# A change to a kernel

A Trainium2 kernel in raw Bass. Each change is traced through the code before it is run; then its result is given, and at the end why.

## The inputs

From the reference program:

~~~python
D_MODEL = 1024
BATCH = 1
SEQ = 1024
DEPTH = 2
DEC_BATCH = 8
DEC_SEQ = 4
PAST_LEN = 256
PAGE_SIZE = 128
HEAD_DIM = 64
RET_HEADS = 6
RET_WIDTH = RET_HEADS * HEAD_DIM
SB_HEADS = 6
SB_WIDTH = SB_HEADS * HEAD_DIM
CONV_WIDTH = 256
CONV_K = 31
MIX_WIDTH = RET_WIDTH + SB_WIDTH + CONV_WIDTH
IN_WIDTH = 4 * RET_WIDTH + 4 * SB_WIDTH + 3 * CONV_WIDTH
RET_CHUNK = 128
SB_BLOCK = 128
SB_BIAS_INIT = -5.0
ROPE_BASE = 10000.0
EPS = 1e-6
kernel_name = 'hybrid_retention_stickbreak_conformer_step'
_drawn_inputs = setup_inputs
def setup_inputs(seed: int = 0) -> dict:
    key = jax.random.key(seed)
    ks = jax.random.split(key, 20)
    n_pages = PAST_LEN // PAGE_SIZE
    n_used = DEC_BATCH * n_pages
    n_pool = n_used + n_used // 4
    f32 = jnp.float32
    nrm = lambda k, s: jax.random.normal(k, s, f32)
    page_table = jax.random.permutation(ks[0], n_pool)[:n_used].reshape(DEC_BATCH, n_pages).astype(jnp.int32)
    return {
        'x_prompt': nrm(ks[1], (BATCH, SEQ, D_MODEL)),
        'x_sample': nrm(ks[2], (DEC_BATCH, DEC_SEQ, D_MODEL)),
        'state_ret': nrm(ks[3], (DEPTH, DEC_BATCH, RET_HEADS, HEAD_DIM, HEAD_DIM)),
        'cache_k': nrm(ks[4], (DEPTH, n_pool, PAGE_SIZE, SB_HEADS, HEAD_DIM)),
        'cache_v': nrm(ks[5], (DEPTH, n_pool, PAGE_SIZE, SB_HEADS, HEAD_DIM)),
        'state_conv': 0.5 * nrm(ks[6], (DEPTH, DEC_BATCH, CONV_K - 1, CONV_WIDTH)),
        'page_table': page_table,
        'norm_pre': 1.0 + 0.05 * nrm(ks[7], (DEPTH, D_MODEL)),
        'w_in': nrm(ks[8], (DEPTH, D_MODEL, IN_WIDTH)) * D_MODEL ** -0.5,
        'ret_gn_w': 1.0 + 0.05 * nrm(ks[9], (DEPTH, RET_WIDTH)),
        'sb_bias': SB_BIAS_INIT + 0.1 * nrm(ks[17], (DEPTH, SB_HEADS)),
        'conv_dw_w': nrm(ks[10], (DEPTH, CONV_K, CONV_WIDTH)) * CONV_K ** -0.5,
        'conv_dw_b': 0.01 * nrm(ks[11], (DEPTH, CONV_WIDTH)),
        'conv_ln_w': 1.0 + 0.05 * nrm(ks[12], (DEPTH, CONV_WIDTH)),
        'conv_ln_b': 0.01 * nrm(ks[13], (DEPTH, CONV_WIDTH)),
        'conv_pw_w': nrm(ks[14], (DEPTH, CONV_WIDTH, CONV_WIDTH)) * CONV_WIDTH ** -0.5,
        'w_out': nrm(ks[15], (DEPTH, MIX_WIDTH, D_MODEL)) * MIX_WIDTH ** -0.5,
        'norm_post': 1.0 + 0.05 * nrm(ks[16], (DEPTH, D_MODEL)),
    }
def setup_inputs(seed=0):
    import zlib
    import numpy as np
    out = dict(_drawn_inputs(seed))
    spreads = {}
    factors = {'sb_bias': 8.0, 'conv_dw_b': 5.37, 'conv_ln_b': 8.0}
    for name, (base, spread) in spreads.items():
        noise = np.random.default_rng([zlib.crc32(name.encode()), seed]).standard_normal(out[name].shape)
        drawn = base * np.exp(spread * noise) if base else spread * noise
        out[name] = __import__('jax').numpy.asarray(drawn.astype(out[name].dtype))
    for name, factor in factors.items():
        out[name] = (out[name] * factor).astype(out[name].dtype)
    return out
~~~

## The kernel

This version passes the check below. Parts that the changes do not touch are left out, as marked.

~~~python
from contextlib import ExitStack
import numpy as np
import concourse.bass as bass
from concourse import mybir
F32 = mybir.dt.float32
F32R = mybir.dt.float32r
BF16 = mybir.dt.bfloat16
I32 = mybir.dt.int32
ALU = mybir.AluOpType
ACT = mybir.ActivationFunctionType
D_MODEL, SEQ, DEPTH = 1024, 1024, 2
DEC_BATCH, DEC_SEQ, PAST_LEN, PAGE = 8, 4, 256, 128
HEAD_DIM, HEADS, CONV_W, CONV_K = 64, 6, 256, 31
N_PAGES = PAST_LEN // PAGE
N_POOL = DEC_BATCH * N_PAGES * 5 // 4
ROPE_BASE, EPS = 10000.0, 1e-6
P = 128
KB = D_MODEL // P
NS = DEC_BATCH * DEC_SEQ
NT = SEQ + NS
CH = 3
CW = NT // CH
QB = SEQ // P
LAST = NT - P
PAIRS = HEADS // 2
CB = CONV_W // P
HIST = CONV_K - 1
PROJ = [
# ... lines 29 to 32 left out
OUT = [("out", f) for f in range(KB)]
BLOCKS = PROJ + OUT
FIRST_COLUMN = {"rq": 0, "rk": 3, "rv": 6, "rg": 9, "sq": 12, "sk": 15, "sv": 18, "sg": 21, "ca": 24, "cb": 26, "cg": 28}
MIX_SLOT = {"r": 0, "s": PAIRS, "c": 2 * PAIRS}
GLU_SLOT = [2, 5]
UNITS = []
# ... lines 39 to 43 left out
NEVER = -(2.0 ** 100)
E_MAX = 2.0 ** 62
EXP_LN = "natural_log_exp_and_others"
C_ID, C_TRI, C_ONE, C_BLK, C_CH, C_ROT, C_CAUSAL, C_CAUSAL9, C_BATCH9, C_EPS = 0, 128, 256, 384, 512, 640, 768, 896, 928, 936
C_NEG = 937
C_ALL = C_NEG + P
D_Q, D_K, D_Q9, D_BOTH9, D_K9, D_STEP, D_STEP9 = 0, 256, 384, 448, 480, 608, 609
D_ALL = 610
V_PRE, V_POST, V_GN, V_BIAS, V_DW, V_DWB, V_LNW, V_LNB, V_PW = 0, 8, 16, 19, 25, 87, 89, 91, 93
V_ALL = 93 + CB * CONV_W
# ... lines 54 to 64 left out
        if m % HEAD_DIM < half:
            c[m + half, C_ROT + m] = -1.0
        else:
            c[m - half, C_ROT + m] = 1.0
    c[:, C_CAUSAL:C_CAUSAL + P] = i[:, None] <= i[None, :]
    row = i - (P - NS)
    col = np.arange(NS)
    own = (row[:, None] >= 0) & (row[:, None] // DEC_SEQ == col[None, :] // DEC_SEQ)
    c[:, C_CAUSAL9:C_CAUSAL9 + NS] = own & (row[:, None] <= col[None, :])
    c[:, C_BATCH9:C_BATCH9 + DEC_BATCH] = (row[:, None] >= 0) & (row[:, None] // DEC_SEQ == np.arange(DEC_BATCH)[None, :])
    c[:, C_EPS] = EPS
    c[:, C_NEG:C_NEG + P] = -1.0
    masks = np.zeros((P, P + 2 * NS), f)
    masks[:, :P] = np.where(i[:, None] < i[None, :], 0.0, NEVER)
    ok = own & (row[:, None] < col[None, :])
    ok = np.repeat(ok.reshape(P, DEC_BATCH, 1, DEC_SEQ), 2, axis=2).reshape(P, 2 * NS)
    masks[:, P:] = np.where(ok, 0.0, NEVER)
    inv = np.power(f(ROPE_BASE), (-2.0 * np.arange(half, dtype=f) / HEAD_DIM).astype(f)).astype(f)
    pos = np.concatenate([np.arange(SEQ), PAST_LEN + np.arange(NS) % DEC_SEQ]).astype(f)
    angle = (inv[i % half][:, None] * pos[None, :]).astype(f).astype(np.float64)
    turn = np.stack([np.cos(angle), np.sin(angle)], 1).astype(f)
    d = np.zeros((PAIRS, P, D_ALL), f)
    for p in range(PAIRS):
        lg = np.log(1.0 - 2.0 ** (-5.0 - (2 * p + i // HEAD_DIM)))[:, None]
        t = np.arange(P)[None, :]
        q = np.exp((t + 1) * lg)
        q9 = np.exp((col[None, :] % DEC_SEQ + 1) * lg)
        for h in range(2):
            mine = i[:, None] // HEAD_DIM == h
            d[p, :, D_Q + h * P:D_Q + (h + 1) * P] = q * mine
            d[p, :, D_Q9 + h * NS:D_Q9 + (h + 1) * NS] = q9 * mine
        d[p, :, D_BOTH9:D_BOTH9 + NS] = q9
        d[p, :, D_K:D_K + P] = np.exp(-(t + 1) * lg) * HEAD_DIM ** -0.5
        d[p, :, D_K9 + P - NS:D_K9 + P] = np.exp(-(col[None, :] % DEC_SEQ + 1) * lg) * HEAD_DIM ** -0.5
        d[p, :, D_STEP] = np.exp(P * lg[:, 0]) * HEAD_DIM
        d[p, :, D_STEP9] = np.exp(DEC_SEQ * lg[:, 0]) * HEAD_DIM
    return c, masks.astype(mybir.dt.np(BF16)), turn, d
class Signal:
    def __init__(self, sem, counts):
        self.sem, self.counts, self.n = sem, counts, 0
    def mark(self, event, by=1):
        self.n += by
        self.counts[event] = self.n
        return by
    def alias(self, event):
        self.counts[event] = self.n
    def at(self, event):
        return self.counts.get(event, 1)
def schedule():
    index = {b: n for n, b in enumerate(BLOCKS)}
    def project(name, j):
        return [("proj", index[(name, j)], c) for c in range(CH)]
    def turned(name, p):
        a = project(name, p)
        return [a[0], a[1], ("rot", name, p, 0), a[2], ("rot", name, p, 1), ("rot", name, p, 2)]
    def values(name, p):
        return project(name, p) + [("vtok", name, p, j) for j in range(CH)]
    def retention_blocks(p):
        return turned("rq", p) + turned("rk", p) + values("rv", p)
    def stick_blocks(p):
        return project("sq", p) + project("sk", p) + values("sv", p)
    def retention(p):
        main = [[("att", p, n)] * (n <= QB) + [("ro", p, n - 1)] * (n > 0) for n in range(QB + 2)]
        return main + [[("ds9", p, 0)], [("ds9", p, 1)]]
    def group_norm(p):
        return [("gn_mean", p, 0), ("gn_mean", p, 1), ("gn_var", p, 0), ("gn_mean", p, 2), ("gn_var", p, 1), ("gn_var", p, 2)]
    def cost(step):
        return {"proj": 8, "taps": 0}.get(step[0], 1)
    def between(main, filler, weights=None):
        weights = weights or [1] * len(main)
        whole, out, done, spent, passed = sum(map(cost, filler)), [], 0, 0, 0
        for group, weight in zip(main, weights):
            out += group
            passed += weight
            while done < len(filler) and (spent + cost(filler[done]) / 2) * sum(weights) <= whole * passed:
                spent += cost(filler[done])
                out.append(filler[done])
                done += 1
        return out + filler[done:]
    taps = [("taps", s) for s in range(1, CONV_K)]
    conv_norm = []
    for c in range(CH):
        conv_norm += [("ln_mean", c), ("ln_var", c)]
    conv_norm += [("ln_act", b) for b in range(CB)] + [("pw", c) for c in range(CH)]
    fill = [
        project("ca", 0) + project("cb", 0) + project("ca", 1) + project("cb", 1) + [("glu_rest",)]
        + between([[x] for x in retention_blocks(0)], taps[:10]),
        between([[x] for x in retention_blocks(1)], taps[18:])
        + between(retention(1), group_norm(0) + project("rg", 0) + project("sg", 0)) + group_norm(1) + project("rg", 1),
        between([[x] for x in retention_blocks(2)], conv_norm)
        + between(retention(2), project("cg", 0) + project("cg", 1) + project("sg", 1)) + group_norm(2) + project("rg", 2),
    ]
    ahead = [[], between(retention(0), taps[10:18]), []]
    steps = [("norm", c) for c in range(CH)]
    for p in range(PAIRS):
        steps += between([[x] for x in stick_blocks(p)], ahead[p])
        main, weights = [[("score", p, 0)]], [2]
        for u, (_, _, width) in enumerate(UNITS):
            main.append([("score", p, u + 1)] if u + 1 < len(UNITS) else [])
            main.append([("stop", p, u)])
            main.append([("weigh", p, u)])
            weights += [2 + width / 256] * 3
        n = len(fill[p]) - (6 if p == 0 else 3)
        late = fill[p][n:]
        steps += between(main, fill[p][:n], weights)
        steps += [("sample_z", p)] + late[:2] + [("sample_t", p)] + late[2:3] + [("sample_v", p)] + late[3:]
    steps += project("sg", PAIRS - 1)
    steps += [("split", c) for c in range(CH)]
    for f in range(KB):
        steps += project("out", f)
    steps += [("post", c) for c in range(CH)]
    return steps
def build(nc, io, counts):
    STEPS = schedule()
    ctx = ExitStack()
    with ctx:
        def sb(name, shape, dt=F32):
            return ctx.enter_context(nc.sbuf_tensor(name, shape, dt))
        def bank(name):
            return ctx.enter_context(nc.psum_tensor(name, [P, 512], F32))
        sems = []
        def sig(name):
            sems.append(ctx.enter_context(nc.semaphore(name)))
            return Signal(sems[-1], counts.setdefault(name, {}))
        H_hi = sb("H_hi", [P, KB, NT], F32R)
        H_lo = sb("H_lo", [P, KB, NT], F32R)
        MX = sb("MX", [P, KB, NT])
        w_raw = sb("w_raw", [P, KB * P])
        w_hi = sb("w_hi", [P, 2, KB * P], F32R)
        w_lo = sb("w_lo", [P, 2, KB * P], F32R)
        const = sb("const", [P, C_ALL])
        masks = sb("masks_sb", [P, P + 2 * NS], BF16)
        ident_b = sb("ident_b", [P, P], BF16)
        turn = sb("turn_sb", [P, 2, NT])
        decay = sb("decay_sb", [P, D_ALL])
        vec = sb("vec_sb", [P, V_ALL])
        pages = sb("pages", [1, DEC_BATCH * N_PAGES], I32)
        ret_q = sb("ret_q", [P, NT])
        ret_k = sb("ret_k", [P, NT])
        ret_v = sb("ret_v", [P, QB + 1, P])
        v_rows = sb("v_rows_sb", [P, NT])
        sb_k = sb("sb_k", [P, NT])
        sb_q = sb("sb_q", [P, 2, NT])
        sb_v = sb("sb_v", [P, QB + 1, P])
        raw_rot = sb("raw_rot", [P, 2, CW])
        rot_a = sb("rot_a", [P, 2, CW])
        squares = sb("squares", [P, 2, CW])
        gate = sb("gate", [P, NT])
        hx = sb("hx", [P, 2, CW])
        rstd = sb("rstd", [P, 1, CW])
        sumsq = sb_k[:].rearrange("p (c n) -> p c n", c=CH)
        xsq = ret_q[:].rearrange("p (c n) -> p c n", c=CH)
        state = sb("state", [P, P])
        state9 = sb("state9", [P, DEC_BATCH, P])
        qd = sb("qd", [P, 2, 2, P])
        kd = sb("kd", [P, 2, P])
        kd_tok = sb("kd_tok", [P, 2, P])
        att = sb("att", [P, 2, 2, P])
        qd9 = att[:, QB % 2, 0, P - NS:P]
        stop = sb("stop", [P, 4, 512])
        weight = sb("weight", [P, 2, 512])
        v_own = hx[:].rearrange("p a n -> p (a n)")[:, 0:512].rearrange("p (b e) -> p b e", b=DEC_BATCH // 2)
# ... lines 227 to 232 left out
        Z = [bank(f"Z{i}") for i in range(4)]
        TOT, AV = bank("TOT"), bank("AV")
        def cc(a, n=P):
            return const[:, a:a + n]
        ident, negtri, ones, blk, ch_mean, rotm = (cc(a) for a in (C_ID, C_TRI, C_ONE, C_BLK, C_CH, C_ROT))
        causal, causal9, batch9, eps, negones = cc(C_CAUSAL), cc(C_CAUSAL9, NS), cc(C_BATCH9, DEC_BATCH), cc(C_EPS, 1), cc(C_NEG)
        def vv(a, n=1):
            return vec[:, a:a + n]
        pw = vec[:, V_PW:V_PW + CB * CONV_W].rearrange("p (k n) -> p k n", k=CB)
        def cs(c):
            return slice(c * CW, (c + 1) * CW)
# ... lines 244 to 247 left out
        U = len(UNITS)
        z9 = Z[0][:, 0:6 * NS]
        def of_head(a, h):
            return a.rearrange("p (g h t) -> p g h t", h=2, t=DEC_SEQ)[:, :, h, :]
        s_vec = sig("s_vec")
        s_decay = sig("s_decay")
        s_w = sig("s_w")
        s_state9 = sig("s_state9")
        s_pagek = sig("s_pagek")
# ... lines 257 to 260 left out
        s_stout = sig("s_stout")
        s_vout = sig("s_vout")
        s_whi = sig("s_whi")
        s_wlo = sig("s_wlo")
        s_full = sig("s_full")
        s_sqa = sig("s_sqa")
# ... lines 267 to 305 left out
        s_load = ctx.enter_context(nc.semaphore("s_load"))
        s_zero = ctx.enter_context(nc.semaphore("s_zero"))
        s_keep = ctx.enter_context(nc.semaphore("s_keep"))
        s_chunk = [ctx.enter_context(nc.semaphore(f"s_chunk{c}")) for c in range(CH)]
        s_first_square = ctx.enter_context(nc.semaphore("s_first_square"))
        s_first_sum = ctx.enter_context(nc.semaphore("s_first_sum"))
        with nc.Block() as block:
            @block.sync
            def _(sp):
                for c in range(CH):
                    sp.dma_start(MX[:, :, cs(c)], io["xT"][:, :, cs(c)]).then_inc(s_chunk[c], 16)
                sp.dma_start(const[:], io["const"]).then_inc(s_load, 16)
                sp.dma_start(masks[:], io["masks"]).then_inc(s_load, 16)
                sp.dma_start(turn[:], io["turn"]).then_inc(s_load, 16)
                sp.dma_start(pages[:], io["page_table"]).then_inc(s_load, 16)
                sp.dma_start(io["yT"], io["xT"]).then_inc(s_keep, 16)
                sp.wait_ge(s_load, 16 * 4)
                sp.wait_ge(s_keep, 16)
            @block.scalar
            def _(act):
                nc.scalar.preload_act_table_set(EXP_LN)
                for n in range(CH * KB):
                    c, k = divmod(n, KB)
                    if k == 0:
                        act.wait_ge(s_chunk[c], 16)
                    if n >= 2:
                        act.wait_ge(s_first_sum, n - 1)
                    nc.scalar.activation(squares[:, n % 2, :], xs[k][:, cs(c)], ACT.Square).then_inc(s_first_square, 1)
            @block.vector
            def _(dve):
                nc.vector.memset(sb_q[:], 0.0).then_inc(s_zero, 1)
                for n in range(CH * KB):
                    c, k = divmod(n, KB)
                    s = squares[:, n % 2, :]
                    dve.wait_ge(s_first_square, n + 1)
                    if k == 0:
                        nc.vector.tensor_copy(xsq[:, c, :], s).then_inc(s_first_sum, 1)
                    else:
                        dve.wait_ge(s_first_sum, n)
                        nc.vector.tensor_tensor(xsq[:, c, :], xsq[:, c, :], s, ALU.add).then_inc(s_first_sum, 1)
                dve.wait_ge(s_load, 16 * 4)
                nc.vector.tensor_copy(ident_b[:], ident).then_inc(s_zero, 1)
                dve.wait_ge(s_zero, 2)
                dve.wait_ge(s_first_sum, CH * KB)
        loop = ExitStack()
        l = loop.enter_context(nc.Fori(0, DEPTH))
        def of_layer(name, *more):
            a = io[name][bass.ds(l, 1)]
            names = "abcdef"[:len(a.shape) - 1]
            a = a.rearrange(f"z {' '.join(names)} -> (z {names[0]}) {' '.join(names[1:])}")
            for i in more:
                a = a[i]
            return a
        jobs = {}
        for step in STEPS:
            if step[0] in ("norm", "proj", "rot", "vtok", "att", "ro", "ds9", "gn_mean", "gn_var", "ln_mean", "ln_var", "post"):
                jobs[step] = len(jobs)
            if step[0] == "pw":
                for b in range(CB):
                    jobs[("pw", b, step[1])] = len(jobs)
        in_order = list(jobs)
        def in_ring(job):
            return ring[jobs[job] % 2][:, 0:CW]
        def bank_of(job):
            return ring[jobs[job] % 2]
        def scores_of(p, n, w):
            return bank_of(("att", p, n))[:, 0:2 * P].rearrange("p (h w) -> p h w", h=2)[:, :, 0:w]
        def turned_keys(p, n):
            return bank_of(("att", p, n))[:, 2 * P:3 * P]
        def outputs_of(p, n):
            return bank_of(("ro", p, n))[:, 0:P]
        def increment(p, n):
            return bank_of(("ro", p, n))[:, P:2 * P]
        def drained(job):
            kind = job[0]
            if kind == "norm":
                s = s_ln
            elif kind == "proj":
                name = BLOCKS[job[1]][0]
                s = {"sq": s_q, "rg": s_gate, "sg": s_gate, "cg": s_gate, "out": s_sqo}.get(name, s_copy)
            elif kind == "rot":
                s = s_rotb
            elif kind in ("vtok", "pw"):
                s = s_copy
            elif kind == "att":
                s, job = s_kd, job[1:]
            elif kind == "ro":
                s, job = s_roc, job[1:]
            elif kind == "ds9":
                s, job = s_st, (job[1], QB, job[2], "sum")
            elif kind in ("gn_mean", "ln_mean"):
                s = s_mid
            else:
                s = s_ln
            return s.sem, s.at(job)
        def job_of(name, j, c):
            return ("proj", BLOCKS.index((name, j)), c)
        rot_uses = [s for s in STEPS if s[0] == "rot"]
        sq_uses, root_uses, gate_uses = [], [], []
        for step in STEPS:
            if step[0] == "gn_mean":
                sq_uses += [("gn_var", step[1], step[2])]
            if step[0] == "ln_mean":
                sq_uses += [("ln_var", step[1], b) for b in range(CB)]
            if step[0] in ("norm", "gn_var", "ln_var", "post"):
                root_uses.append(step)
            if step[0] == "proj" and BLOCKS[step[1]][0] in ("cb", "rg", "sg", "cg") and step[2] == CH - 1:
                gate_uses.append(BLOCKS[step[1]])
            if step[0] == "ln_act":
                gate_uses.append(step)
        v_uses = [s for s in STEPS if s[0] == "vtok" and s[3] == CH - 1]
        layer = ExitStack()
        block = layer.enter_context(nc.Block())
        @block.sync
        def _(sp):
            def load_weights(i):
                if i < len(BLOCKS):
                    if i > 0:
                        sp.wait_ge(s_wlo.sem, s_wlo.at(i - 1))
                    sp.dma_start(w_raw[:], of_layer("w", i)).then_inc(s_w.sem, s_w.mark(i, 16))
            def load_pair(p):
                if p > 0:
                    sp.wait_ge(s_st.sem, s_st.at((p - 1, QB, 1)))
                    sp.wait_ge(s_dec.sem, s_dec.at((p - 1, QB)))
                    sp.wait_ge(s_stout.sem, s_stout.at(p - 1))
                sp.dma_start(decay[:], io["decay"][p]).then_inc(s_decay.sem, s_decay.mark(p, 16))
                sp.dma_start(state9[:], of_layer("state_ret", p)).then_inc(s_state9.sem, s_state9.mark(p, 16))
            def load_pages(p, name, s):
                for i in range(DEC_BATCH * N_PAGES):
                    at = sp.value_load(pages[0:1, i:i + 1], min_val=0, max_val=N_POOL - 1)
                    a = io[name][bass.ds(l, 1), bass.ds(at, 1), p]
                    sp.dma_start(page[:, i, :], a.rearrange("z y p n -> (z y p) n")).then_inc(s.sem, s.mark(p, 16))
            def store_y(m):
                c, k = divmod(m, KB)
                sp.wait_ge(s_new.sem, s_new.at(m))
                sp.dma_start(io["yT"][:, k, cs(c)], MX[:, k, cs(c)]).then_inc(s_out.sem, s_out.mark("all", 16))
            sp.dma_start(vec[:], of_layer("vec")).then_inc(s_vec.sem, s_vec.mark("vec", 16))
            load_weights(0)
            load_pair(0)
            sp.dma_start(glu9[:, :, :, 0:HIST], of_layer("state_conv")).then_inc(s_hist.sem, s_hist.mark("hist", 16))
            load_pages(0, "cache_k", s_pagek)
            for step in STEPS:
                kind = step[0]
                if kind == "proj" and step[2] == 0:
                    load_weights(step[1] + 1)
                elif kind == "glu_rest":
                    sp.wait_ge(s_glu.sem, s_glu.at("rest"))
                    sp.wait_ge(s_hist.sem, s_hist.at("hist"))
                    for b in range(CB):
                        sp.dma_start(of_layer("conv_p")[:, b], glu[b][:, SEQ - HIST:SEQ]).then_inc(s_out.sem, s_out.mark("conv", 16))
                    sp.dma_start(of_layer("conv_s"), glu9[:, :, :, DEC_SEQ:]).then_inc(s_out.sem, s_out.mark("conv", 16))
                elif kind == "vtok" and step[1] == "sv" and step[3] == 0:
                    p = step[2]
                    sp.wait_ge(s_copy.sem, s_copy.at(job_of("sv", p, CH - 1)))
                    sp.dma_start(of_layer("k_rows", p), sb_k[:]).then_inc(s_vout.sem, s_vout.mark(p, 16))
                    sp.dma_start(of_layer("v_rows", p), v_rows[:]).then_inc(s_vout.sem, s_vout.mark(p, 16))
                elif kind == "ds9" and step[2] == 1:
                    p = step[1]
                    sp.wait_ge(s_st.sem, s_st.at((p, QB, 1)))
                    sp.dma_start(of_layer("state_p", p), state[:]).then_inc(s_stout.sem, s_stout.mark(p, 16))
                    sp.dma_start(of_layer("state_s", p), state9[:]).then_inc(s_stout.sem, s_stout.mark(p, 16))
                    if p < PAIRS - 1:
                        load_pair(p + 1)
                elif kind == "sample_z":
                    sp.wait_ge(s_z.sem, s_z.at((step[1], "sample")))
                    load_pages(step[1], "cache_v", s_pagev)
                elif kind == "sample_v" and step[1] < PAIRS - 1:
                    sp.wait_ge(s_av.sem, s_av.at((step[1], "sample")))
                    load_pages(step[1] + 1, "cache_k", s_pagek)
                elif kind == "post":
                    for k in range(KB):
                        n = step[1] * KB + k
                        if n >= 2:
                            sp.wait_ge(s_new.sem, s_new.at(n - 2))
                        else:
                            sp.wait_ge(s_ds.sem, s_ds.at((PAIRS - 1, QB, 1)))
                        sp.dma_start(hx[:, n % 2, :], io["yT"][:, k, cs(step[1])]).then_inc(
                            s_x[n % 2].sem, s_x[n % 2].mark(n, 16))
                        if n >= 1:
                            store_y(n - 1)
            store_y(CH * KB - 1)
            sp.wait_ge(s_out.sem, s_out.at("all"))
            sp.wait_ge(s_stout.sem, s_stout.at(PAIRS - 1))
            sp.wait_ge(s_vout.sem, s_vout.at(PAIRS - 1))
        @block.tensor
        def _(pe):
            def claim(job):
                if jobs[job] >= 2:
                    pe.wait_ge(*drained(in_order[jobs[job] - 2]))
            for step in STEPS:
                kind = step[0]
                if kind == "norm":
                    claim(step)
                    nc.tensor.matmul(in_ring(step), ones, xsq[:, step[1], :], start=True, stop=True).then_inc(
                        s_full.sem, s_full.mark(step))
                elif kind == "proj":
                    i, c = step[1:]
                    claim(step)
                    if c == 0:
                        pe.wait_ge(s_wlo.sem, s_wlo.at(i))
                    if i == 0 or i == len(PROJ):
                        src = "norm" if i == 0 else "split"
                        pe.wait_ge(s_hlo.sem, s_hlo.at((src, c, KB - 1)))
# ... lines 509 to 606 left out
                elif kind == "score":
                    p, u = step[1:]
                    kb, q0, n = UNITS[u]
                    for h in range(2):
                        if u >= 2:
                            pe.wait_ge(s_a.sem, s_a.at((p, u - 2, h)))
                        elif h == 0 and u == 0:
                            if p > 0:
                                pe.wait_ge(s_a.sem, s_a.at((p - 1, "sample")))
# ... lines 616 to 660 left out
                    pe.wait_ge(s_a.sem, s_a.at((p, U - 1, 1)))
                    pe.wait_ge(s_pagek.sem, s_pagek.at(p))
                    nc.tensor.matmul(z9[:, 2 * w:3 * w], sb_k[:, LAST:NT], q9, start=True, stop=False, skip_group_check=True)
                    nc.tensor.matmul(z9[:, 2 * w:3 * w], ident_b[:], masks[:, P:P + w], start=False, stop=False, skip_group_check=True)
                    for b in range(DEC_BATCH):
                        for g in range(N_PAGES):
                            last = nc.tensor.matmul(zs[:, g, b], page[:, b * N_PAGES + g, :], q9[:, b], start=False,
                                                    stop=False, skip_group_check=True)
                    last.then_inc(s_z.sem, s_z.mark((p, "sample")))
                elif kind == "sample_t":
                    p = step[1]
                    w = 2 * NS
                    pe.wait_ge(s_sp.sem, s_sp.at((p, "sample")))
                    s9 = stop9[:].rearrange("p g n -> p (g n)")
                    nc.tensor.matmul(z9, negtri, s9, start=False, stop=False, skip_group_check=True)
                    nc.tensor.matmul(z9[:, 0:2 * w], negones, s9[:, w:3 * w], start=False, stop=False, skip_group_check=True)
                    nc.tensor.matmul(z9[:, 0:w], negones, s9[:, 2 * w:3 * w], start=False, stop=True,
                                     skip_group_check=True).then_inc(s_za.sem, s_za.mark((p, "sample")))
                elif kind == "sample_v":
                    p = step[1]
                    w = 2 * NS
                    pe.wait_ge(s_a.sem, s_a.at((p, "sample")))
                    pe.wait_ge(s_pagev.sem, s_pagev.at(p))
                    pe.wait_ge(s_o.sem, s_o.at((p, U - 1)))
                    nc.tensor.matmul(AV[:, 0:w], sb_v[:, QB, :], weight9[:, 2, :], start=True, stop=False, skip_group_check=True)
                    for b in range(DEC_BATCH):
                        for g in range(N_PAGES):
                            q = slice(b * 2 * DEC_SEQ, (b + 1) * 2 * DEC_SEQ)
                            last = nc.tensor.matmul(AV[:, q], page[:, b * N_PAGES + g, :], weight9[:, g, q],
                                                    start=False, stop=(b == DEC_BATCH - 1 and g == N_PAGES - 1), skip_group_check=True)
                    last.then_inc(s_av.sem, s_av.mark((p, "sample")))
                elif kind == "post":
                    claim(step)
                    pe.wait_ge(s_mid.sem, s_mid.at(("sum", KB - 1, step[1])))
                    nc.tensor.matmul(in_ring(step), ones, sumsq[:, step[1], :], start=True, stop=True).then_inc(
                        s_full.sem, s_full.mark(step))
        @block.scalar
        def _(act):
            def weights_hi(i):
                if i < len(BLOCKS):
                    act.wait_ge(s_w.sem, s_w.at(i))
                    if i >= 2:
                        act.wait_ge(s_full.sem, s_full.at(("proj", i - 2, CH - 1)))
                    nc.scalar.activation(w_hi[:, i % 2, :], w_raw[:], ACT.Copy).then_inc(s_whi.sem, s_whi.mark(i))
            def root(src, scale, use):
                n = root_uses.index(use)
                if n >= 1:
                    old = root_uses[n - 1]
                    if old[0] == "norm":
                        act.wait_ge(s_hx.sem, s_hx.at((old[1], KB - 1)))
                    elif old[0] == "post":
                        act.wait_ge(s_scaled.sem, s_scaled.at((old[1], KB - 1)))
                    else:
                        act.wait_ge(s_mid.sem, s_mid.at(("root", n - 1)))
                nc.scalar.activation(rstd[:, 0, :], src, ACT.Ln, bias=eps, scale=scale).then_inc(s_ln.sem, s_ln.mark(use))
                act.wait_ge(s_ln.sem, s_ln.at(use))
                nc.scalar.activation(rstd[:, 0, :], rstd[:, 0, :], ACT.Exp, scale=-0.5).then_inc(
                    s_rstd.sem, s_rstd.mark(use))
            def square(src, use):
                n = sq_uses.index(use)
                if n >= 2:
                    old = sq_uses[n - 2]
                    act.wait_ge(s_full.sem, s_full.at(old if old[0] == "gn_var" else old[:2]))
                nc.scalar.activation(squares[:, n % 2, :], src, ACT.Square).then_inc(s_sqa.sem, s_sqa.mark(use))
            def gate_free(use):
                n = gate_uses.index(use)
                if n >= 1:
                    old = gate_uses[n - 1]
                    s = s_mid if old[0] == "ln_act" else (s_glu if old[0] == "cb" else s_mix)
                    act.wait_ge(s.sem, s.at(old))
            def sigmoid(src, use, **affine):
                nc.scalar.activation(gate[:], src, ACT.Sigmoid, **affine).then_inc(s_sig.sem, s_sig.mark(use))
                nc.scalar.preload_act_table_set(EXP_LN)
            def exp_scores(p, u):
                kb, q0, n = UNITS[u]
                if u >= 2:
                    act.wait_ge(s_za.sem, s_za.at((p, u - 2, 1)))
                    if UNITS[u - 2][0] > 0:
                        act.wait_ge(s_tot.sem, s_tot.at((p, u - 2)))
                elif p > 0:
                    act.wait_ge(s_tot.sem, s_tot.at((p - 1, U - 1)))
                for h in range(2):
                    act.wait_ge(s_z.sem, s_z.at((p, u, h)))
                    nc.scalar.activation(stop[:, (2 * u + h) % 4, 0:n], Z[2 * (u % 2) + h][:, 0:n], ACT.Exp,
                                         bias=vv(V_BIAS + 2 * p + h)).then_inc(s_e.sem, s_e.mark((p, u, h)))
            def ln_scores(p, u):
                n = UNITS[u][2]
                for h in range(2):
                    s = stop[:, (2 * u + h) % 4, 0:n]
                    act.wait_ge(s_min.sem, s_min.at((p, u, h)))
                    nc.scalar.activation(s, s, ACT.Ln, bias=1.0).then_inc(s_l.sem, s_l.mark((p, u, h)))
            act.wait_ge(s_vec.sem, s_vec.at("vec"))
            weights_hi(0)
            for step in STEPS:
                kind = step[0]
                if kind == "norm":
                    c = step[1]
                    act.wait_ge(s_full.sem, s_full.at(step))
                    root(in_ring(step), 1.0 / D_MODEL, step)
                    for k in range(KB):
                        act.wait_ge(s_hx.sem, s_hx.at((c, k)))
                        nc.scalar.activation(H_hi[:, k, cs(c)], hx[:, k % 2, :], ACT.Copy).then_inc(
                            s_hhi.sem, s_hhi.mark(("norm", c, k)))
                elif kind == "proj":
                    i, c = step[1:]
                    name, j = BLOCKS[i]
                    if c == 0:
                        weights_hi(i + 1)
                    act.wait_ge(s_full.sem, s_full.at(step))
                    src = in_ring(step)
                    if name in ("rq", "rk"):
                        n = rot_uses.index(("rot", name, j, c))
                        if n >= 2:
                            act.wait_ge(s_rope.sem, s_rope.at(rot_uses[n - 2]))
                        nc.scalar.activation(raw_rot[:, n % 2, :], src, ACT.Copy).then_inc(s_copy.sem, s_copy.mark(step))
                    elif name in ("rv", "sv"):
                        n = v_uses.index(("vtok", name, j, CH - 1))
                        if c == 0 and n > 0:
                            act.wait_ge(s_full.sem, s_full.at(v_uses[n - 1]))
                            if name == "rv":
                                act.wait_ge(s_vout.sem, s_vout.at(j - 1))
                        nc.scalar.activation(v_rows[:, cs(c)], src, ACT.Copy).then_inc(s_copy.sem, s_copy.mark(step))
                    elif name == "sk":
                        if j > 0 and c == 0:
                            act.wait_ge(s_z.sem, s_z.at((j - 1, "sample")))
                            act.wait_ge(s_vout.sem, s_vout.at(j - 1))
                        nc.scalar.activation(sb_k[:, cs(c)], src, ACT.Copy).then_inc(s_copy.sem, s_copy.mark(step))
                    elif name == "ca":
                        act.wait_ge(s_hx.sem, s_hx.at((CH - 1, KB - 1)))
                        nc.scalar.activation(glu[j][:, cs(c)], src, ACT.Copy).then_inc(s_copy.sem, s_copy.mark(step))
                    elif name in ("cb", "rg", "sg", "cg"):
                        if c == 0:
                            gate_free((name, j))
                        nc.scalar.activation(gate[:, cs(c)], src, ACT.Copy).then_inc(s_copy.sem, s_copy.mark(step))
                        if c == CH - 1:
                            act.wait_ge(s_copy.sem, s_copy.at(step))
                            sigmoid(gate[:], (name, j))
                    elif name == "out":
                        nc.scalar.activation(xs[j][:, cs(c)], src, ACT.Copy).then_inc(s_copy.sem, s_copy.mark(step))
                        if 3 * j + c >= 2:
                            a, b = divmod(3 * j + c - 2, 3)
                            act.wait_ge(s_mid.sem, s_mid.at(("sum", a, b)))
                        else:
                            act.wait_ge(s_full.sem, s_full.at(("gn_var", PAIRS - 1, CH - 1)))
                        nc.scalar.activation(squares[:, (3 * j + c) % 2, :], src, ACT.Square).then_inc(
                            s_sqo.sem, s_sqo.mark(step))
                elif kind == "vtok":
                    _, name, p, j = step
                    if p > 0 and j == 0:
                        if name == "rv":
                            act.wait_ge(s_ds.sem, s_ds.at((p - 1, QB, 1)))
                        else:
                            act.wait_ge(s_av.sem, s_av.at((p - 1, "sample")))
                    to = ret_v if name == "rv" else sb_v
                    act.wait_ge(s_full.sem, s_full.at(step))
                    nc.scalar.activation(to[:, 3 * j:3 * j + 3, :],
                                         ring[jobs[step] % 2][:, 0:3 * P].rearrange("p (n e) -> p n e", n=3),
                                         ACT.Copy).then_inc(s_copy.sem, s_copy.mark(step))
                elif kind == "att":
# ... lines 820 to 884 left out
                elif kind in ("sample_z", "sample_t"):
                    p = step[1]
                    name, to, ready, done = ("e", stop9, s_z, s_e) if kind == "sample_z" else ("a", weight9, s_za, s_a)
                    act.wait_ge(ready.sem, ready.at((p, "sample")))
                    if p > 0 and name == "e":
                        act.wait_ge(s_av.sem, s_av.at((p - 1, "sample")))
                    for h in range(2):
# ... lines 892 to 918 left out
        def _(dve):
            def softplus(p, u):
                n = UNITS[u][2]
                for h in range(2):
                    s = stop[:, (2 * u + h) % 4, 0:n]
                    dve.wait_ge(s_l.sem, s_l.at((p, u, h)))
                    nc.vector.scalar_tensor_tensor(out=s, in0=Z[2 * (u % 2) + h][:, 0:n], scalar=vv(V_BIAS + 2 * p + h), in1=s,
                                                   op0=ALU.add, op1=ALU.max).then_inc(s_sp.sem, s_sp.mark((p, u, h)))
            dve.wait_ge(s_vec.sem, s_vec.at("vec"))
            for step in STEPS:
                kind = step[0]
                if kind == "norm":
                    c = step[1]
                    dve.wait_ge(s_rstd.sem, s_rstd.at(step))
                    for k in range(KB + 1):
# ... lines 934 to 941 left out
                        if k > 0:
                            m = k - 1
                            dve.wait_ge(s_hhi.sem, s_hhi.at(("norm", c, m)))
                            nc.vector.tensor_tensor(H_lo[:, m, cs(c)], hx[:, m % 2, :], H_hi[:, m, cs(c)].bitcast(F32),
                                                    ALU.subtract).then_inc(s_hlo.sem, s_hlo.mark(("norm", c, m)))
                elif kind == "proj":
                    i, c = step[1:]
                    name, j = BLOCKS[i]
                    src = in_ring(step)
                    if name == "sq":
                        if j > 0 and c == 0:
                            dve.wait_ge(s_z.sem, s_z.at((j - 1, "sample")))
                        dve.wait_ge(s_full.sem, s_full.at(step))
# ... lines 955 to 957 left out
                        last.then_inc(s_q.sem, s_q.mark(step))
                    elif name == "cb" and c == CH - 1:
                        dve.wait_ge(s_sig.sem, s_sig.at((name, j)))
                        nc.vector.tensor_tensor(glu[j], glu[j], gate[:], ALU.mult).then_inc(s_glu.sem, s_glu.mark((name, j)))
# ... lines 962 to 980 left out
                    elif name == "out":
                        dve.wait_ge(s_sqo.sem, s_sqo.at(step))
                        s = squares[:, (3 * j + c) % 2, :]
                        if j == 0:
                            dve.wait_ge(s_z.sem, s_z.at((PAIRS - 1, "sample")))
                            dve.wait_ge(s_vout.sem, s_vout.at(PAIRS - 1))
                            nc.vector.tensor_copy(sumsq[:, c, :], s).then_inc(s_mid.sem, s_mid.mark(("sum", j, c)))
                        else:
# ... lines 989 to 991 left out
                elif kind == "rot":
# ... lines 993 to 998 left out
                    dve.wait_ge(s_rotb.sem, s_rotb.at(step))
                    if p > 0 and c == 0:
                        dve.wait_ge(s_dec.sem, s_dec.at((p - 1, QB)))
                    to = ret_q if name == "rq" else ret_k
                    nc.vector.tensor_tensor(to[:, cs(c)], rot_a[:, n % 2, :], raw_rot[:, n % 2, :], ALU.add).then_inc(
                        s_rope.sem, s_rope.mark(step))
                elif kind == "glu_rest":
                    dve.wait_ge(s_glu.sem, s_glu.at(("cb", CB - 1)))
                    for b in range(CB):
# ... lines 1008 to 1016 left out
                    dve.wait_ge(s_hist.sem, s_hist.at("hist"))
                elif kind == "taps":
                    for s in range(step[1], step[1] + 1):
                        for b in range(CB):
# ... lines 1021 to 1029 left out
                elif kind == "att":
# ... lines 1031 to 1039 left out
                    last.then_inc(s_attm.sem, s_attm.mark((p, n)))
                elif kind == "ro" and step[2] < QB:
                    p, n = step[1:]
                    if n == 0:
# ... lines 1044 to 1166 left out
        def _(pool):
            def weights_lo(i):
                if i < len(BLOCKS):
                    pool.wait_ge(s_whi.sem, s_whi.at(i))
                    if i >= 2:
                        pool.wait_ge(s_full.sem, s_full.at(("proj", i - 2, CH - 1)))
                    nc.gpsimd.tensor_tensor(w_lo[:, i % 2, :], w_raw[:], w_hi[:, i % 2, :].bitcast(F32), ALU.subtract).then_inc(
                        s_wlo.sem, s_wlo.mark(i))
            def decays(p, n):
                if n > QB:
# ... lines 1177 to 1190 left out
            for step in STEPS:
                kind = step[0]
                if kind == "proj":
                    i, c = step[1:]
                    name, j = BLOCKS[i]
                    if c == 0:
                        weights_lo(i + 1)
# ... lines 1198 to 1243 left out
        layer.close()
        nums = [x.num for x in sems]
        assert sorted(nums) == list(range(min(nums), max(nums) + 1))
        nc.sync.sem_clear(range(min(nums), max(nums) + 1))
        nc.all_engine_barrier()
        loop.close()
def kernel(x_prompt, x_sample, state_ret, cache_k, cache_v, state_conv, page_table,
# ... lines 1251 to 1254 left out
    L, B, D = DEPTH, DEC_BATCH, HEAD_DIM
# ... lines 1256 to 1259 left out
    def by_partition(a):
        return a.reshape(L, -1, P).transpose(0, 2, 1)
    x = np.concatenate([x_prompt.reshape(SEQ, D_MODEL), x_sample.reshape(NS, D_MODEL)])
    columns = [FIRST_COLUMN[name] + j for name, j in PROJ]
    w = np.concatenate([w_in.reshape(L, KB, P, -1, P)[:, :, :, columns], w_out.reshape(L, KB, P, KB, P)], 3)
    w = w.transpose(0, 3, 2, 1, 4).reshape(L, len(BLOCKS), P, KB * P)
    states = np.zeros((L, PAIRS, 2, D, B, 2, D), np.float32)
    s = state_ret.reshape(L, B, PAIRS, 2, D, D)
# ... lines 1268 to 1294 left out
    def assemble(counts):
        nc = bacc.Bacc("TRN2", target_bir_lowering=False, num_devices=1, dynamic_dma_scratch_size=1024)
        io = {k: nc.dram_tensor(f"in_{k}", v.shape, mybir.dt.from_np(v.dtype), kind="ExternalInput").ap() for k, v in ins.items()}
        io |= {k: nc.dram_tensor(f"out_{k}", v, F32, kind="ExternalOutput").ap() for k, v in outs.items()}
        build(nc, io, counts)
        return nc
    counts = {}
    assemble(counts)
    nc = assemble(counts)
    r = run_bass_kernel_spmd(nc, [{f"in_{k}": v for k, v in ins.items()}], core_ids=[0]).results[0]
    got = {k: np.asarray(r[f"out_{k}"]) for k in outs}
    y = got["yT"].transpose(2, 1, 0).reshape(NT, D_MODEL)
    sp = got["state_p"].reshape(L, PAIRS, 2, D, 2, D)
    sp = np.stack([sp[:, :, h, :, h, :] for h in range(2)], 2).reshape(L, 1, HEADS, D, D)
# ... lines 1309 to 1311 left out
    def rows(a):
        a = a.transpose(0, 3, 1, 2).reshape(L, NT, HEADS, D)
        return a[:, :SEQ].reshape(L, 1, SEQ, HEADS, D), a[:, SEQ:].reshape(L, B, DEC_SEQ, HEADS, D)
# ... lines 1315 to 1320 left out
~~~

## The check

Each version is built for the chip and then run in the instruction-level simulator with its race detector on. The run must end, and the outputs must be finite and agree with the reference within bounds. A version can fail by a data race, a semaphore race, a deadlock, NaN or inf, wrong values, a read of memory that it has not written, or a refusal by the build. The simulator fills memory that was never written with NaN and refuses most reads of bytes that still belong to an earlier tile.

## Change 1, to the kernel above

~~~diff
--- before.py
+++ after.py
@@ -129,7 +129,7 @@
     def group_norm(p):
         return [("gn_mean", p, 0), ("gn_mean", p, 1), ("gn_var", p, 0), ("gn_mean", p, 2), ("gn_var", p, 1), ("gn_var", p, 2)]
     def cost(step):
-        return {"proj": 8, "taps": 0}.get(step[0], 1)
+        return {"proj": 8, "taps": 2}.get(step[0], 1)
     def between(main, filler, weights=None):
         weights = weights or [1] * len(main)
         whole, out, done, spent, passed = sum(map(cost, filler)), [], 0, 0, 0
@@ -418,11 +418,6 @@
         block = layer.enter_context(nc.Block())
         @block.sync
         def _(sp):
-            def load_weights(i):
-                if i < len(BLOCKS):
-                    if i > 0:
-                        sp.wait_ge(s_wlo.sem, s_wlo.at(i - 1))
-                    sp.dma_start(w_raw[:], of_layer("w", i)).then_inc(s_w.sem, s_w.mark(i, 16))
             def load_pair(p):
                 if p > 0:
                     sp.wait_ge(s_st.sem, s_st.at((p - 1, QB, 1)))
@@ -440,15 +435,12 @@
                 sp.wait_ge(s_new.sem, s_new.at(m))
                 sp.dma_start(io["yT"][:, k, cs(c)], MX[:, k, cs(c)]).then_inc(s_out.sem, s_out.mark("all", 16))
             sp.dma_start(vec[:], of_layer("vec")).then_inc(s_vec.sem, s_vec.mark("vec", 16))
-            load_weights(0)
             load_pair(0)
             sp.dma_start(glu9[:, :, :, 0:HIST], of_layer("state_conv")).then_inc(s_hist.sem, s_hist.mark("hist", 16))
             load_pages(0, "cache_k", s_pagek)
             for step in STEPS:
                 kind = step[0]
-                if kind == "proj" and step[2] == 0:
-                    load_weights(step[1] + 1)
-                elif kind == "glu_rest":
+                if kind == "glu_rest":
                     sp.wait_ge(s_glu.sem, s_glu.at("rest"))
                     sp.wait_ge(s_hist.sem, s_hist.at("hist"))
                     for b in range(CB):
@@ -696,6 +688,11 @@
                         s_full.sem, s_full.mark(step))
         @block.scalar
         def _(act):
+            def load_weights(i):
+                if i < len(BLOCKS):
+                    if i > 0:
+                        act.wait_ge(s_wlo.sem, s_wlo.at(i - 1))
+                    act.dma_start(w_raw[:], of_layer("w", i)).then_inc(s_w.sem, s_w.mark(i, 16))
             def weights_hi(i):
                 if i < len(BLOCKS):
                     act.wait_ge(s_w.sem, s_w.at(i))
@@ -749,8 +746,10 @@
                     s = stop[:, (2 * u + h) % 4, 0:n]
                     act.wait_ge(s_min.sem, s_min.at((p, u, h)))
                     nc.scalar.activation(s, s, ACT.Ln, bias=1.0).then_inc(s_l.sem, s_l.mark((p, u, h)))
+            load_weights(0)
             act.wait_ge(s_vec.sem, s_vec.at("vec"))
             weights_hi(0)
+            load_weights(1)
             for step in STEPS:
                 kind = step[0]
                 if kind == "norm":
@@ -766,6 +765,8 @@
                     name, j = BLOCKS[i]
                     if c == 0:
                         weights_hi(i + 1)
+                    elif c == 2:
+                        load_weights(i + 2)
                     act.wait_ge(s_full.sem, s_full.at(step))
                     src = in_ring(step)
                     if name in ("rq", "rk"):
~~~

### Trace

1. The diff, hunk by hunk.
 - `cost`: taps go from weight 0 to 2, so every `between` call with taps in its filler places steps differently. This touches `STEPS`, the ring order in `jobs`, and `late`.
 - SP `load_weights` is removed. It wrote `w_raw`, waited `s_wlo` and incremented `s_w`.
 - SP's first `load_weights(0)` is removed, and so is its `proj` branch; the `elif` for `glu_rest` becomes `if`.
 - ACT gets the same function with `act.wait_ge` and `act.dma_start`.
 - ACT prelude: `load_weights(0)` comes first and `load_weights(1)` follows `weights_hi(0)`.
 - ACT `proj`: `load_weights(i + 2)` at c == 2.

2. Is the tap order kept? `fill[0]` holds taps 1 to 10, `ahead[1]` 11 to 18 and `fill[1]` 19 to 30. `between` never reorders its filler. `glu_rest` precedes tap 1 and `conv_norm` is in `fill[2]`. The order holds.

3. What does `late` become for p = 0? `retention_blocks(0)` has 18 groups. Ten taps cost 20, and tap d is placed once (2d+1)*18 <= 20*passed, which gives passed = 1, 3, 5, 7, 9, 10, 12, 14, 16, 18. The last six entries become rv c2, vtok 0, tap 9, vtok 1, vtok 2, tap 10, instead of three rv projections and three vtoks. The samples use Z[0] and AV rather than the ring. `jobs`, `rot_uses` and `v_uses` are rebuilt from `STEPS`. The printed lines give no conflict; the tap bodies are left out.

4. Is each load issued before its wait? At proj (0,0), `weights_hi(1)` waits for load 1, issued in the prelude. At (0,2), load 2 waits `s_wlo.at(1)`; Pool's `weights_lo(1)` belongs to step (0,0) and waits `s_whi.at(1)`, already issued by ACT. In the middle, at (10,2), load 12 waits lo(11). Pool runs that at (10,0) after `s_full` of (9,2), which is an earlier PE step. At the end `i < len(BLOCKS)` stops the loads. Projections never interleave with each other, because each `between` has them on one side only. No cycle shows; Pool's prelude call of `weights_lo(0)` is left out.

5. Is `w_raw` overwritten too early, or `s_w` ambiguous? Load i waits `s_wlo.at(i - 1)`; that Pool read followed `s_whi`, which followed `s_w.at(i - 1)`. Both readers are finished and the previous 16 increments have arrived, so values 16, 32, 48 are unambiguous. A DMA from ACT is HWDGE and legal by the Trainium skill's DMA page. `of_layer` now uses `l` on ACT; nothing printed forbids it.

6. What did the weight loads on SP order besides the weights? SP's other transfers on that queue include, at the first `vtok` of `sv`:
 `sp.dma_start(of_layer("v_rows", p), v_rows[:]).then_inc(s_vout.sem, s_vout.mark(p, 16))`
 This reads `v_rows`. The next writer is ACT at `rv`:
 `nc.scalar.activation(v_rows[:, cs(c)], src, ACT.Copy)`.
 Its guards are `s_full.at(v_uses[n - 1])`, a PE read, and
 `act.wait_ge(s_vout.sem, s_vout.at(j - 1))`.

7. By numbers: pair p runs `stick_blocks(p)` and then `fill[p]`, so sv p precedes rv p. The marks of `s_vout` are 32, 64 and 96 for p = 0, 1, 2. For rv 0 the wait is `at(-1)`, which is not in `counts` and so returns 1. For rv 1 it is 32, and for rv 2 it is 64. The store of `v_rows` for the same pair ends only at 32, 64 and 96. In each case the explicit wait falls short of the store that reads the buffer.

8. What closed this before? `load_weights` came later on SP's queue than the store, and ACT waited for its `s_w` in `weights_hi(i + 1)` before copying rv. Both are 128-partition transfers. The Trainium skill's DMA page says that within one queue of an engine, a later descriptor's completion guarantees that an earlier one has finished reading. So the later weight load's full count told ACT that `v_rows` had been read. That is the only printed link from the store to the rv copy.

9. Does it survive? Weight loads now sit on ACT's own row of rings. The same page says nothing orders reads there against SP's: its read-order statement is for one queue. The strong semaphore write orders earlier writes to destinations, and does not state that another queue's source reads have finished.

10. Could another SP transfer cover it? For pair 0, `conv_p` and `conv_s` follow the store, but no printed wait on their `s_out` comes before rv 0; `cache_v` pages are issued at `sample_z`, after rv c0 and c1. For pair 1, `load_pair(1)` follows at ds9 (0,1), but its counts serve decay and state9, and rv 1 has no printed wait on them. For pair 2, `ahead[2]` is empty and the ds9 of pair 1 is earlier. The next wait on `s_vout` beyond those is at `sk` of the next pair or at `out`, both after rv. Nothing printed closes it.

11. Other SP reads: `sb_k` is protected by `sk`'s `s_vout.at(j - 1)`, correct there because the store is the previous pair's. `state` and `state9` have `s_stout.at(p - 1)` in `load_pair`. MX stores wait `s_new`, and page reloads wait `s_z` or `s_av`.

12. Weighing: the weight path is sound and the tap shift looks harmless. The `v_rows` overwrite at rv has lost its only visible order against the SP store. In time, the store of pair 0 is likely finished well before rv 0, so values may survive, but a detector that judges by order should report SP's DMA read against ACT's write. The forecast is a data race, with some doubt because the detector might go by actual overlap.

Verdict before the run: it fails with a data race (chance of passing: 30 in 100).

### Result

The version failed with a semaphore race.

~~~text
SemaphoreRace: Activation (I-6781) waits for semaphore $111 s_vout >= 1, which can be met by SP (I-503) (incremented it to 16) and also by SP (I-504) (incremented it to 32): on hardware the wait may pass after either.
~~~

## Trying a fix

Step 7 found it: rv 0 asks `s_vout.at(-1)`, the message's 1, which I-503 (to 16) or I-504 (to 32) can meet. `at(j)` asks for both stores of the same pair, 32, 64 and 96. This also mends rv 1 and rv 2; `sk` rightly keeps `at(j - 1)`.

~~~diff
--- before.py
+++ after.py
@@ -780,5 +780,5 @@
                             act.wait_ge(s_full.sem, s_full.at(v_uses[n - 1]))
                             if name == "rv":
-                                act.wait_ge(s_vout.sem, s_vout.at(j - 1))
+                                act.wait_ge(s_vout.sem, s_vout.at(j))
                         nc.scalar.activation(v_rows[:, cs(c)], src, ACT.Copy).then_inc(s_copy.sem, s_copy.mark(step))
                     elif name == "sk":
~~~

ACT now overwrites `v_rows` only after both row stores of its own pair. SP issues them at the first sv `vtok`, before rv in `STEPS`, and needs only earlier work, so no cycle shows. The next pair's increments follow ACT's sv copies and cannot meet the wait. What remains is another read order that the weight loads gave, such as the `conv_p` reads; later SP loads likely cover it. The shifted taps rest partly on left-out lines. Chance of passing: 84 in 100.

The patched version passed the check.

The run confirms that `at(j)` at rv closes the reported race and that the check finds no other fault; the patched version was not run on a chip. The patch cures the fault and keeps the weight loads on ACT. The wait also covers the `k_rows` store, which reads `sb_k` and not `v_rows`; the two stores share one semaphore, so only their joint full count shows that the `v_rows` store is done. The forecast's `conv_p` cover guesses at left-out lines. `return self.counts.get(event, 1)` still turns a missing key into 1.

## Why change 1 failed

An increment that a wait does not count, but that could meet it instead and that the waiter does not already know, is safe only if ordered after the wait or after the counted increments; the two row stores had neither order. The message names the two increments that can meet the wait. Before, ACT's `s_w` wait, on a weight load later in SP's queue, protected the line. On a chip, by the Trainium skill's DMA page, only the full count means landed data, so 1 can pass while `v_rows` is being read.

The trace in hindsight. Step 7 holds in what it states but stops one step short. It found that `at(-1)` "is not in `counts` and so returns 1", and used this only to show that the wait "falls short of the store". The check lists a semaphore race among the faults, and the two printed lines `then_inc(s_vout.sem, s_vout.mark(p, 16))` show that both 16 and 32 satisfy 1.

Step 8 found the right lost link, the `s_w` wait, but carried only the read of `v_rows` through it and not the two increments. Step 5 tested `s_w` for ambiguity; no step tested `s_vout` so. Step 12 then ranked a data race first, although the ambiguous wait stands before the overwrite in ACT's own stream.

The missing order on `v_rows` named in steps 6 to 10 is, by the printed lines, a hazard for all three pairs, though the message does not report it. The patched version does not have it, since `at(j)` waits for that pair's own store.

To carry over. When a DMA stream moves to another issuing engine, list each wait that leaned on the old queue's order and compute its literal threshold, including first-trip keys that fall to a default. A wait is at fault, even before the buffer is touched, when an increment that it does not count, but that could meet it instead and that the waiter does not already know, is ordered neither after the wait nor after the increments that it counts.
